# A change to a kernel

A Trainium2 kernel in raw Bass. Each change is traced through the code before it is run; then its result is given, and at the end why.

## The inputs

From the reference program:

~~~python
D_MODEL = 1024
BATCH = 1
SEQ = 256
DEPTH = 2
CHUNK = 64
Q_BLOCK = 128
MEM_LEN = 256
A_HEADS = 8
A_HEAD_DIM = 64
A_LEFT_CHUNKS = 8
A_BAND = (A_LEFT_CHUNKS + 1) * CHUNK
A_REL_MIN = -(CHUNK - 1)
A_REL_MAX = 256
A_REL_SIZE = A_REL_MAX - A_REL_MIN + 1
B_HEADS = 8
B_Q_LORA = 384
B_KV_LORA = 256
B_NOPE = 64
B_ROPE = 32
B_V = 64
ROPE_BASE = 10000.0
C_HEADS = 8
C_HEAD_DIM = 64
N_BRANCHES = 3
BRANCH_WIDTH = 512
A_COLS = 3 * A_HEADS * A_HEAD_DIM
B_COLS = B_Q_LORA + B_KV_LORA + B_ROPE
C_COLS = 3 * C_HEADS * C_HEAD_DIM
GATE_COLS = N_BRANCHES * D_MODEL
IN_COLS = A_COLS + B_COLS + C_COLS + C_HEADS + GATE_COLS
XA_HEADS = 4
XA_HEAD_DIM = 128
FFN_HIDDEN = ((8 * D_MODEL // 3 + 255) // 256) * 256
LN_EPS = 1e-5
RMS_EPS = 1e-6
CTX_LEN = 256
GRID_W = 64
A_WIDTH = 512
A_GROUPS = 4
CHUNK_2 = 128
B_QK_DIM = 64
B_V_DIM = 2 * B_QK_DIM
B_WIDTH = B_HEADS * B_V_DIM
QK_COLS = 2 * B_HEADS * B_QK_DIM
ROPE_THETA = 10000.0
C_WIDTH = 512
CONV_W = 3
N_BRANCH = 3
A_U = 0
def setup_inputs(seed=0):
    out = dict(first_inputs(seed))
    for name, value in second_inputs(seed + 1).items():
        if name != "x":
            out[name + "_2"] = value
    return out
def setup_inputs(seed=0):
    import zlib
    import numpy as np
    out = dict(_drawn_inputs(seed))
    spreads = {}
    factors = {'b_gate': 8.0,
     'b_q_norm': 8.0,
     'b_kv_norm': 8.0,
     'norm1_g_2': 4.497,
     'norm2_g_2': 18.791,
     'sgu_ln_g_2': 49.944,
     'sgu_b_2': 49.648,
     'q_norm_g_2': 29.551,
     'k_norm_g_2': 34.774,
     'lam_q1_2': 3.299,
     'lam_k1_2': 200.0,
     'lam_q2_2': 6.346,
     'lam_k2_2': 200.0,
     'subln_g_2': 200.0,
     'ffn_conv_b_2': 20.447}
    for name, (base, spread) in spreads.items():
        noise = np.random.default_rng([zlib.crc32(name.encode()), seed]).standard_normal(out[name].shape)
        drawn = base * np.exp(spread * noise) if base else spread * noise
        out[name] = __import__('jax').numpy.asarray(drawn.astype(out[name].dtype))
    for name, factor in factors.items():
        out[name] = (out[name] * factor).astype(out[name].dtype)
    return out
~~~

## The kernel

This version passes the check below. Parts that the changes do not touch are left out, as marked.

~~~python
from collections import Counter
from contextlib import ExitStack, contextmanager
import concourse.bass as bass
from concourse import mybir
F32, F32R, I32, BF16 = mybir.dt.float32, mybir.dt.float32r, mybir.dt.int32, mybir.dt.bfloat16
ALU, ACT, AX = mybir.AluOpType, mybir.ActivationFunctionType, mybir.AxisListType
P, D, T, L = 128, 1024, 256, 2
KD = D // P
CH = 512
SLOTS, UNIT = 4, 1024
FFN = 2816
NCH = FFN // 256
# ... lines 13 to 17 left out
QL, KVL, NH = 384, 256, 8
# ... lines 19 to 23 left out
C1 = dict(ident=0, ones=128, flip=256, mask=384, perm=896, invf=1024, sign=1025)
# ... lines 25 to 28 left out
class Count:
# ... lines 30 to 38 left out
    def next(self, sem, n=1, view=""):
        self.seen[(sem.name, view)] += n
        return self.value((sem.name, view))
    def ahead(self, sem, n=1, view=""):
        value = self.next(sem, n, view)
        self.seen[(sem.name, view)] -= n
        return value
    def skip(self, sem, n=1, view=""):
        self.seen[(sem.name, view)] += n
    @contextmanager
    def loop(self, count):
        me = (self.name, self.n)
        self.n += 1
        before = Counter(self.seen)
        with self.eng.Fori(0, count) as i:
            self.loops.append((i, self.strides.get(me, {})))
            yield i
            self.loops.pop()
        per = {k: v - before[k] for k, v in self.seen.items() if v != before[k]}
        self.found[me] = per
        for k, v in per.items():
            self.seen[k] = before[k] + v * count
def at(start, n):
    return slice(start, start + n) if isinstance(start, int) else bass.ds(start, n)
def build(nc, a, strides):
    found = {}
    with ExitStack() as ctx:
        def sb(name, words, dt=F32, parts=P):
            return ctx.enter_context(nc.sbuf_tensor(name, [parts, words], dt))
        x = sb("x", KD * T)
        in_hi, in_lo = sb("in_hi", KD * T, F32R), sb("in_lo", KD * T, F32R)
        Z = sb("Z", 72 * T)
        br_hi, br_lo = sb("br_hi", 16 * T, F32R), sb("br_lo", 16 * T, F32R)
# ... lines 72 to 75 left out
        probs = sb("probs", 4 * CH)
        ytok = sb("ytok", 2 * T)
        c1, c2 = sb("c1", NC1), sb("c2", NC2 + 4)
        cosE, sinE = sb("cosE", T), sb("sinE", T)
# ... lines 80 to 84 left out
        small = sb("small", 256)
# ... lines 86 to 90 left out
        lin = ctx.enter_context(nc.psum_tensor("lin", [P, 2, 2 * CH], F32))
        aux = ctx.enter_context(nc.psum_tensor("aux", [P, 4, CH], F32))
        def sem(name):
            return ctx.enter_context(nc.semaphore(name))
# ... lines 95 to 97 left out
        units_used = sem("units_used")
        x_ready = sem("x_ready")
        x_hi = sem("x_hi")
        inputs_ready = sem("inputs_ready")
# ... lines 102 to 109 left out
        proj_ready = sem("proj_ready")
        rope_in = sem("rope_in")
        rope_swap = sem("rope_swap")
        rope_done = sem("rope_done")
# ... lines 114 to 116 left out
        logf_ready = sem("logf_ready")
        f_bc = sem("f_bc")
        ftok_read = sem("ftok_read")
# ... lines 120 to 129 left out
        y_lo_done = sem("y_lo_done")
# ... lines 131 to 146 left out
        qk_ss = sem("qk_ss")
        qk_std = sem("qk_std")
        qk_norm = sem("qk_norm")
# ... lines 150 to 155 stand in the diff
        kv_landed = sem("kv_landed")
        lam_sum = sem("lam_sum")
        lam_exp = sem("lam_exp")
# ... lines 159 to 179 left out
        lin_free = [ctx.enter_context(nc.semaphore(f"lin_free{i}")) for i in range(2)]
        def zt(i, n=1):
            return Z[:, i * T:(i + n) * T]
        def zdyn(i, n=1, lo=0, hi=P):
            return Z[lo:hi, at(i * T, n * T)]
        def three(ap, n):
            return ap.rearrange("p (n t) -> p n t", n=n)
        def over(ap, n, parts=P):
            return ap.unsqueeze(1).to_broadcast([parts, n, T])
# ... lines 189 to 198 left out
        def chunk_units(unit, view, k, kn, kper, c, width=CH):
# ... lines 200 to 245 left out
        def second_units(unit, loop, l):
            k = l * KD
            for j in range(2):
                chunk_units(unit, w_in2, k, KD, 2, j * CH)
# ... lines 250 to 258 stand in the diff
            ffn_units(unit, loop, gu2, kview(a["ffn_down_2"]), l)
        def context_kv_units(unit, l):
# ... lines 261 to 273 left out
        def _(sp):
# ... lines 275 to 279 left out
            sp.dma_start(bforget[:, :], a["b_forget"].unsqueeze(0).to_broadcast([P, L * NH])).then_inc(bf_landed, 16)
# ... lines 281 to 307 left out
        def _(pool):
            t = Count(pool, "pool", strides, found)
            pool.sem_inc(lo_ready, SLOTS)
            n = [0]
            def lo_part(src):
# ... lines 313 to 315 left out
                pool.tensor_tensor(wlo[slot][:, :], raw[slot][:, :], whi[slot][:, :].bitcast(F32),
                                   ALU.subtract).then_inc(lo_ready, 1)
            def pass_slots(l):
                t.skip(raw_free, ADA_UNITS - SLOTS)
                for _ in range(SLOTS):
                    pool.wait_ge(raw_free, t.next(raw_free))
                    pool.sem_inc(lo_ready, 1)
# ... lines 323 to 325 left out
        def _(pe):
            t = Count(pe, "pe", strides, found)
            n = [0]
            ident, ones = c1[:, 0:128], c1[:, 128:256]
# ... lines 330 to 341 left out
            def feature_chunk(p, kn, kper, base=0, src=None, width=CH, tiles=((0, P), (P, P), (2 * P, P), (3 * P, P)), fresh=False):
                xh, xl = src or (in_hi, in_lo)
                pe.wait_ge(lin_free[p], t.next(lin_free[p]))
                for k0 in range(0, kn, kper):
                    if fresh and k0 in (0, KD // 2):
                        pe.wait_ge(inputs_ready, t.next(inputs_ready))
                    wh, wl = next_unit()
                    for k in range(k0, k0 + kper):
                        for j, (c, w) in enumerate(tiles):
                            c += (k - k0) * width
                            mm = product(lin[0:w, p, j * T:(j + 1) * T], wh[:, c:c + w], wl[:, c:c + w],
                                         tile(xh, base + k), tile(xl, base + k), k == 0 and j % 2 == 0, k == kn - 1)
                    mm.then_inc(units_used, 1)
# ... lines 355 to 358 left out
            def token_chunk(p, src=None):
                xh, xl = src or (in_hi, in_lo)
                pe.wait_ge(lin_free[p], t.next(lin_free[p]))
# ... lines 362 to 370 left out
            def wide(kn, src, fresh=False):
                xh, xl = src
                pe.wait_ge(lin_free[0], t.next(lin_free[0]))
                pe.wait_ge(lin_free[1], t.next(lin_free[1]))
                for k in range(kn):
                    if fresh and k in (0, KD // 2):
                        pe.wait_ge(inputs_ready, t.next(inputs_ready))
# ... lines 378 to 382 left out
            def feature_mean(out, src, ready, done):
                for k in range(KD):
                    if k % 4 == 0:
                        pe.wait_ge(ready, t.next(ready))
                    mm = pe.matmul(out, ones, src[:, k * T:(k + 1) * T], start=(k == 0), stop=(k == KD - 1))
                mm.then_inc(done, 1)
            def ffn():
                pe.wait_ge(inputs_ready, t.ahead(inputs_ready))
# ... lines 391 to 403 left out
                with t.loop(NCH // 2):
                    feature_chunk(1, KD, 2)
                    down(0)
                    feature_chunk(0, KD, 2)
                    down(1)
                pe.wait_ge(hid_lo, t.next(hid_lo))
                for k in range(2):
                    for half in range(2):
                        wh, wl = next_unit()
                        for c in range(4):
                            j = half * 4 + c
# ... lines 415 to 427 stand in the diff
                for u in units:
                    slot = n[0] % SLOTS
# ... lines 430 to 436 left out
            def modulation_trans():
                pe.wait_ge(lin_free[1], t.next(lin_free[1]))
                pe.wait_ge(mod_row, t.next(mod_row))
                for j in range(4):
                    mm = pe.matmul(lin[:, 1, 2 * j:2 * j + 2], ytok[0:2, j * P:(j + 1) * P], ident[0:2, 0:2],
                                   start=True, stop=True)
                mm.then_inc(mod_trans, 1)
            def head_fours(rows, rel=False):
                with t.loop(2) as i:
                    def scores(h):
# ... lines 447 to 454 stand in the diff
                            if rows == 64:
                                r, q = 64 * (h % 2), h // 2 * T + tt * P
                                mm = pe.matmul(out, k_st[r:r + 64, q:q + P], k_st[r:r + 64, (2 + h // 2) * T:(3 + h // 2) * T],
                                               start=True, stop=not rel)
                            else:
                                mm = pe.matmul(out, k_st[0:rows, h * T + tt * P:h * T + (tt + 1) * P],
                                               Z[0:rows, at(i * (4 * T) + (26 + h) * T, T)], start=True, stop=True)
                            if rel:
                                mm = pe.matmul(out, c1[:, C1["flip"]:C1["flip"] + P],
# ... lines 464 to 491 left out
            def head_pairs(pairs, rows, vbase, dv):
                with t.loop(pairs) as pair:
                    pe.wait_ge(y_lo_done, t.next(y_lo_done))
# ... lines 495 to 529 left out
            def first_layer():
# ... lines 531 to 541 left out
                feature_chunk(0, KD, 2)
                token_chunk(1)
                pe.wait_ge(lin_free[0], t.next(lin_free[0]))
                for k0 in range(0, KD, 4):
                    wh, wl = next_unit()
                    for k in range(k0, k0 + 4):
                        w = slice((k - k0) * NH, (k - k0 + 1) * NH)
                        for tt in range(2):
                            s = slice(k * T + tt * P, k * T + (tt + 1) * P)
# ... lines 551 to 556 stand in the diff
                    pe.wait_ge(lin_free[p], t.next(lin_free[p]))
                    for u in range(2):
                        wh, wl = next_unit()
                        for k in range(3):
                            for j in range(2):
                                c, o = k * 192 + j * 96, (2 * u + j) * T
# ... lines 563 to 568 stand in the diff
                    for u in range(2):
                        wh, wl = next_unit()
                        for k in range(2):
                            for j in range(2):
                                c, o = k * 256 + j * P, (2 * u + j) * T
                                product(lin[:, 1, o:o + T], wh[:, c:c + P], wl[:, c:c + P],
                                        tile(br_hi, 11 + k), tile(br_lo, 11 + k), k == 0 and j == 0, k == 1)
                            vh, vl = (three(w[:, k * 256:(k + 1) * 256], 2)[:, :, 64:128] for w in (wh, wl))
                            for tt in range(2):
                                s = slice((11 + k) * T + tt * P, (11 + k) * T + (tt + 1) * P)
# ... lines 579 to 614 stand in the diff
                feature_mean(aux[:, 3, 0:T], x, resid_ready, mean_ready)
                token_chunk(0, (br_hi, br_lo))
                feature_mean(aux[:, 2, 0:T], zt(32, 8), sq_ready, var_ready)
                feature_chunk(1, KD, 2, fresh=True)
                head_pairs(2, P, 28, P)
                pe.wait_ge(y_lo_done, t.ahead(y_lo_done))
                wide(4, (br_hi, br_lo))
# ... lines 622 to 639 left out
            def diff_heads(kts):
                def scores(n):
# ... lines 642 to 644 left out
                    pe.wait_ge(lin_free[tt], t.next(lin_free[tt]))
# ... lines 646 to 669 left out
            def second_layer(kts, rotate):
# ... lines 671 to 681 left out
                feature_chunk(1, KD, 2)
                qk_squares()
                for c in range(3):
                    feature_chunk(c % 2, KD, 2)
                    qk_partners(c, rotate)
                    qk_squares()
                feature_chunk(1, KD, 2)
                qk_partners(3, rotate)
                feature_chunk(0, KD, 2)
# ... lines 691 to 705 stand in the diff
                ffn()
            pe.sem_inc(raw_free, SLOTS)
            pe.sem_inc(units_used, SLOTS)
            t.skip(lo_ready, SLOTS)
# ... lines 710 to 729 left out
        def _(act):
            t = Count(act, "act", strides, found)
            n = [0]
            def hi_parts(count):
                for _ in range(count):
# ... lines 735 to 738 left out
                    act.activation(whi[slot][:, :], raw[slot][:, :], ACT.Copy).then_inc(hi_ready, 1)
# ... lines 740 to 745 left out
            def evacuate(p, units, dst, src=None, func=ACT.Copy):
                chunk_done(units)
                act.activation(dst, lin[:, p, :] if src is None else src, func).then_inc(lin_free[p], 1)
            def input_hi(dst, src):
                act.wait_ge(x_ready, t.next(x_ready))
                act.activation(dst, src, ACT.Copy).then_inc(x_hi, 1)
            def root(dst, src, done, scale, e):
                act.activation(dst, src, ACT.Sqrt, bias=eps[0:dst.shape[0], e:e + 1], scale=scale).then_inc(done, 1)
# ... lines 754 to 765 left out
            def head_fours():
                def exps(h):
# ... lines 768 to 772 left out
                    act.drain().then_inc(exp_done, 1)
                with t.loop(2):
                    exps(0)
                    for h in range(4):
# ... lines 777 to 779 left out
                        act.activation(probs[:, 2 * CH:3 * CH], aux[:, 2, :], ACT.Copy).then_inc(pt_ready, 1)
            def head_pairs(pairs):
                with t.loop(pairs):
                    for s in range(2):
                        act.wait_ge(maxed, t.next(maxed))
                        for tt in range(2):
                            c, o = 2 * s + tt, slice(s * CH + tt * T, s * CH + (tt + 1) * T)
                            act.activation(probs[:, o], aux[:, s, tt * T:(tt + 1) * T], ACT.Exp,
                                           bias=small[:, 132 + c:133 + c], accum_out=small[:, 136 + c:137 + c])
                        act.drain().then_inc(exp_done, 1)
# ... lines 790 to 807 stand in the diff
            def ffn(conv):
                def hidden(p, units):
# ... lines 810 to 818 left out
                    act.activation(br_hi[:, p * CH:(p + 1) * CH], zt(12 + 2 * p, 2), ACT.Copy).then_inc(hid_hi, 1)
# ... lines 820 to 824 left out
            def first_layer(l):
                for tt in range(2):
                    src = a["rel"][at(l * NH, NH), :]
                    win = bass.AP(src.tensor, src.offset + (129 - tt * P), [[1, P], [2 * T, NH], [1, T]])
                    act.dma_start(zt(50 + tt * NH, NH).rearrange("p (h t) -> p h t", h=NH), win).then_inc(bias_landed, 16)
# ... lines 830 to 834 left out
                act.drain()
# ... lines 836 to 843 left out
                evacuate(0, 2, small[:, 0:16], lin[:, 0, 0:16])
                act.drain().then_inc(f_raw, 1)
                act.wait_ge(f_abs, t.next(f_abs))
                act.activation(small[:, 64:80], small[:, 48:64], ACT.Exp, scale=-1.0)
                act.drain()
                act.activation(small[:, 80:96], small[:, 64:80], ACT.Ln, bias=eps[:, 2:3]).then_inc(f_log, 1)
# ... lines 850 to 855 stand in the diff
                                   ACT.Copy).then_inc(lin_free[1], 1)
                    act.activation(three2(zt(34, 4))[:, :, half * T:(half + 1) * T], three2(lin[:, 0, :])[:, :, 0:T],
                                   ACT.Copy).then_inc(lin_free[0], 1)
                act.drain().then_inc(proj_ready, 1)
                for _ in range(3):
                    head_fours()
                for sl in range(SLOTS):
# ... lines 863 to 869 stand in the diff
                consumed(8)
                evacuate(1, 4, zt(4, 4))
# ... lines 872 to 875 left out
                act.drain().then_inc(proj_ready, 1)
# ... lines 877 to 894 left out
            def qk_square(c):
                act.drain()
                act.activation(probs[:, 0:2 * CH], zt(8 + 4 * c, 4), ACT.Square).then_inc(qk_sq, 1)
# ... lines 898 to 900 left out
            def store_kv(l):
                act.drain().then_inc(v_stored, 1)
# ... lines 903 to 905 left out
            def diff_heads(kts):
                def exps(n):
                    p = n % 2
                    act.wait_ge(maxed, t.next(maxed))
                    for m in range(2):
                        i = act.activation(probs[:, (2 * p + m) * CH:(2 * p + m) * CH + kts * P],
                                           lin[:, p, m * CH:m * CH + kts * P], ACT.Exp,
                                           bias=stat(n, "minus")[:, m:m + 1], accum_out=stat(n, "total")[:, m:m + 1])
                    i.then_inc(lin_free[p], 1)
                    act.drain().then_inc(exp_done, 1)
                with t.loop(2):
                    exps(0)
                    for n in range(8):
# ... lines 919 to 921 left out
                        act.activation(probs_t[:, 0:kts * P], aux[:, 0, 0:kts * P], ACT.Copy).then_inc(pt_ready, 1)
            def second_layer(l, kts, rotate):
                act.dma_start(zt(60, 2), a["sgu_w"][at(l * P, P), :]).then_inc(sgu_landed, 16)
                act.dma_start(zt(62, 2), a["sgu_b"][at(l, 1), :].to_broadcast([P, CH])).then_inc(sgu_landed, 16)
                act.dma_start(zt(64), a["lam"][at(l, 1), :].to_broadcast([P, T])).then_inc(sgu_landed, 16)
# ... lines 927 to 930 left out
                act.activation(small[:, 18:20], small[:, 16:18], ACT.Exp).then_inc(lam_exp, 1)
                evacuate(0, 4, zt(0, 4), func=ACT.Gelu_apprx_tanh)
                evacuate(1, 4, zt(4, 4), func=ACT.Gelu_apprx_tanh)
                act.drain().then_inc(gelu_ready, 1)
# ... lines 935 to 952 left out
                act.drain().then_inc(proj_ready, 1)
                evacuate(1, 4, zt(24, 4))
                input_hi(br_hi[:, 12 * T:16 * T], zt(66, 4))
# ... lines 956 to 958 left out
                diff_heads(kts)
                if not rotate:
# ... lines 961 to 970 stand in the diff
                ffn(True)
                consumed(4)
                act.wait_ge(resid2, t.next(resid2, 2))
            for p in range(2):
                act.sem_inc(lin_free[p], 1)
            act.wait_ge(c_landed, t.next(c_landed, 16))
            act.activation(silc[:, :], silc[:, :], ACT.Silu).then_inc(silu_c, 1)
            t.skip(units_used, SLOTS, "done")
            act.dma_start(zt(66, 4), a["const_z"]).then_inc(zconst_landed, 16)
            act.dma_start(ytok[0:96, 0:T].bitcast(I32), a["positions"].to_broadcast([96, T])).then_inc(pos_landed, 16)
# ... lines 981 to 983 left out
            for table in (sinE, cosE):
                act.wait_ge(rope_ang, t.next(rope_ang))
                act.activation(table[0:96, :], probs[0:96, 0:T], ACT.Sin).then_inc(rope_sin, 1)
# ... lines 987 to 1010 left out
        def _(dve):
            t = Count(dve, "dve", strides, found)
            settle = dve.drain
            def copy(dst, src):
                return dve.tensor_scalar(dst, src, 1.0, None, ALU.mult)
            def tt_(dst, a0, b0, op):
                return dve.tensor_tensor(dst, a0, b0, op)
            def skip(units):
                t.skip(units_used, units)
            def chunk_done(units):
                dve.wait_ge(units_used, t.next(units_used, units))
            def input_lo(dst, src, hi):
                dve.wait_ge(x_hi, t.next(x_hi))
                tt_(dst, src, hi.bitcast(F32), ALU.subtract).then_inc(inputs_ready, 1)
# ... lines 1025 to 1030 left out
            def split_halves(src, scale=None, shift=None):
                for h in range(2):
                    if scale:
                        scale(h)
                        settle()
                    if h == 1:
                        input_lo(in_lo[:, half(0)], src[:, half(0)], in_hi[:, half(0)])
                    if shift:
                        shift(h)
                    settle().then_inc(x_ready, 1)
                input_lo(in_lo[:, half(1)], src[:, half(1)], in_hi[:, half(1)])
            def pair(hi, lo, i, k):
                return hi[:, i * T:(i + k) * T], lo[:, i * T:(i + k) * T]
            def residual(units, src):
                chunk_done(units)
                for p in range(2):
                    xs = x[:, half(p)]
                    if src is None:
                        dve.scalar_tensor_tensor(xs, xs, ALPHA, lin[:, p, :], ALU.mult, ALU.add).then_inc(lin_free[p], 1)
# ... lines 1050 to 1066 left out
            def head_fours(stage, vbase, mask, y, mods):
                l, part = mods
                with t.loop(2) as i:
# ... lines 1070 to 1085 left out
                    def take(b):
# ... lines 1087 to 1091 left out
                        tt_(lo, src, hi.bitcast(F32), ALU.subtract).then_inc(y_lo_done, 1)
                    def modulation_row():
                        dve.wait_ge(raw_free, t.next(raw_free, 4))
                        copy(ytok[0:2, :], lin[0:2, 0, 0:CH]).then_inc(lin_free[0], 1)
                        settle().then_inc(mod_row, 1)
                    def modulation_bias(c):
                        dve.wait_ge(mod_trans, t.next(mod_trans))
                        bias = par2_all[:, at(i * 8 + (l * NP2 + (P2["ada_b"] + part * 16 + c * 4)), 4)]
                        tt_(mods_all[:, at(i * 16 + (l * 96 + (part * 32 + c * 8)), 8)].rearrange("p (t s) -> p t s", s=2),
                            lin[:, 1, 0:8].rearrange("p (t s) -> p t s", s=2),
                            bias.unsqueeze(2).to_broadcast([P, 4, 2]), ALU.add).then_inc(lin_free[1], 1)
                    stage(i)
                    copy(three(staged_v[:, :], 2), three(zt(vbase, 4), 2)[:, :, at(i * T, T)]).then_inc(staged, 1)
# ... lines 1105 to 1116 left out
            def head_pairs(pairs, stage, dv, y):
                with t.loop(pairs) as i:
# ... lines 1119 to 1138 left out
                    hi, lo = (b[:, at(i * (w * T) + y * T, w * T)] for b in (br_hi, br_lo))
                    copy(hi, aux[:, 0, 0:w * T])
                    settle()
                    tt_(lo, aux[:, 0, 0:w * T], hi.bitcast(F32), ALU.subtract).then_inc(y_lo_done, 1)
            def stage_paired(q, k):
                def stage(i):
                    dve.tensor_scalar(k_st[:, 0:2 * T], zdyn(i * 2 + q, 2), 64 ** -0.5, None, ALU.mult)
# ... lines 1146 to 1151 stand in the diff
                dve.tensor_scalar(qd, zdyn(i * 2 + s), 128 ** -0.5, None, ALU.mult)
                return copy(kd, zdyn(i * 2 + (4 + s)))
            chunk_mask = c1[:, C1["mask"]:C1["mask"] + 2 * T]
            def mask_chunks(i, h, dst, src):
                tt_(dst, src, chunk_mask, ALU.add)
# ... lines 1157 to 1176 stand in the diff
                        par = cst[:, 16 * p:16 * p + 16]
                        copy(par, par2[:, at(j * 16 + P2["ffn_conv"], 16)])
                        settle()
# ... lines 1180 to 1183 left out
                        for c in range(4):
                            dve.tensor_scalar(o[c], u[c], w[c][:, 1:2], w[c][:, 3:4], ALU.mult, ALU.add)
# ... lines 1186 to 1193 left out
                        last.then_inc(lin_free[p], 1)
# ... lines 1195 to 1201 left out
                    tt_(h, zt(8 + 2 * p, 2), value, ALU.mult).then_inc(hid_f32, 1)
                    if conv:
                        settle()
                    else:
                        settle().then_inc(lin_free[p], 1)
                    dve.wait_ge(hid_hi, t.next(hid_hi))
                    tt_(br_lo[:, p * CH:(p + 1) * CH], h, br_hi[:, p * CH:(p + 1) * CH].bitcast(F32),
                        ALU.subtract).then_inc(hid_lo, 1)
# ... lines 1210 to 1214 left out
            def first_layer(l):
# ... lines 1216 to 1225 left out
                copy(Z[64:96, 17 * T:18 * T], Z[96:128, 17 * T:18 * T]).then_inc(rope_in, 1)
                dve.wait_ge(f_raw, t.next(f_raw))
                f, v, nv, av, ln, lf = (small[:, i:i + 16] for i in (0, 16, 32, 48, 80, 96))
                tt_(three(v, 2), three(f, 2), bforget[:, at(l * NH, NH)].unsqueeze(1).to_broadcast([P, 2, NH]), ALU.add)
                settle()
                dve.tensor_scalar(nv, v, -1.0, None, ALU.mult)
                settle()
                tt_(av, v, nv, ALU.max).then_inc(f_abs, 1)
                dve.tensor_scalar(small[:, 208:224], v, 0.0, None, ALU.min)
# ... lines 1235 to 1244 stand in the diff
                settle()
# ... lines 1246 to 1264 stand in the diff
                        dve.scalar_tensor_tensor(zt(50 + tt * NH + h), fk, small[:, 112 + tt * NH + h:113 + tt * NH + h],
                                                        zt(68 + tt), ALU.subtract, ALU.subtract)
# ... lines 1267 to 1273 stand in the diff
                head_pairs(2, stage_memory, P, 0)
                t.skip(proj_ready)
# ... lines 1276 to 1299 left out
            def gated_residual(units, gate, src):
                chunk_done(units)
                for k in range(KD):
# ... lines 1303 to 1305 left out
                    if k % 4 == 3:
                        if src is None:
                            i.then_inc(lin_free[k // 4], 1)
# ... lines 1309 to 1326 left out
            def diff_heads(kts):
                with t.loop(2) as i:
                    def stage(b):
                        for m in range(2):
# ... lines 1331 to 1333 left out
                            if kts == 4:
                                if b == 0 and m == 0:
                                    dve.wait_ge(kv_landed, t.ahead(kv_landed, 16))
# ... lines 1337 to 1344 left out
                    def combine(n):
# ... lines 1346 to 1353 left out
                        dve.scalar_tensor_tensor(p0, p1, ratio[:, 1:2], p0, ALU.mult, ALU.add).then_inc(probs_ready, 1)
# ... lines 1355 to 1368 left out
            def second_layer(l, stream, kts, rotate):
# ... lines 1370 to 1376 left out
                dve.tensor_reduce(small[:, 16:18], three(probs[:, 0:P], 2), AX.X, ALU.add).then_inc(lam_sum, 1)
# ... lines 1378 to 1409 left out
                dve.wait_ge(proj_ready, t.next(proj_ready))
# ... lines 1411 to 1442 left out
                dve.tensor_scalar(var, var, 2.0 ** 10 / P, RMS_EPS, ALU.mult, ALU.add).then_inc(yb_sum, 1)
                dve.wait_ge(yb_std, t.next(yb_std))
                dve.reciprocal(r, r)
                settle()
# ... lines 1447 to 1460 stand in the diff
                gated_residual(4, 40, aux)
            dve.memset(eps[:, 0:1], LN_EPS)
            dve.memset(eps[:, 1:2], RMS_EPS)
# ... lines 1464 to 1469 stand in the diff
            dve.wait_ge(par_landed, t.next(par_landed, 32))
            dve.wait_ge(bf_landed, t.next(bf_landed, 16))
            dve.wait_ge(const_landed, t.next(const_landed, 32))
            dve.wait_ge(x_landed, t.next(x_landed, 16))
            split_halves(x)
            dve.wait_ge(pos_landed, t.next(pos_landed, 16))
            ang, turns, r = probs[0:96, T:2 * T], probs[0:96, 2 * T:3 * T], probs[0:96, 0:T]
# ... lines 1477 to 1521 left out
def shape_constants():
    import numpy as np
    i = np.arange(P)
    c1 = np.zeros((P, NC1), np.float32)
# ... lines 1526 to 1534 left out
    c1[64:96, C1["invf"]] = np.tile(invf, 2)
# ... lines 1536 to 1553 left out
def kernel(**inputs):
# ... lines 1555 to 1560 left out
    c1, cz, c2 = shape_constants()
    one = [tiles(v[n]) for n in ("ln_mix_g", "ln_mix_b", "ln_xa_g", "ln_xa_b", "ln_ffn_g", "ln_ffn_b")]
    gate = tiles(v["b_gate"]).reshape(L, 3, P, 2, 4).transpose(0, 2, 3, 1, 4).reshape(L, P, 24)
# ... lines 1564 to 1600 left out
~~~

## The check

Each version is built for the chip and then run in the instruction-level simulator with its race detector on. The run must end, and the outputs must be finite and agree with the reference within bounds. A version can fail by a data race, a semaphore race, a deadlock, NaN or inf, wrong values, a read of memory that it has not written, or a refusal by the build. The simulator fills memory that was never written with NaN and refuses most reads of bytes that still belong to an earlier tile.

## Change 1, to the kernel above

~~~diff
--- before.py
+++ after.py
@@ -150,6 +150,8 @@
         qk_swap = sem("qk_swap")
         qk_done = sem("qk_done")
         v_stored = sem("v_stored")
+        gate_used = sem("gate_used")
+        uq_ready = sem("uq_ready")
         mod_row = sem("mod_row")
         mod_trans = sem("mod_trans")
         kv_sent = sem("kv_sent")
@@ -250,9 +252,8 @@
             for j in (0, 1, 2, 3, 6, 7, 8, 4, 5):
                 chunk_units(unit, w_in2, k, KD, 2, QK_COL + j * CH)
             mix = kview(a["w_mix_2"])
-            br = [(8, 4, 1), (12, 8, 2), (20, 4, 1)]
-            with loop(2) as d:
-                for n, (k0, kn, kper) in enumerate(br):
+            for n, k0, kn, kper in ((0, 8, 4, 1), (2, 20, 4, 1), (1, 12, 8, 2)):
+                with loop(2) as d:
                     chunk_units(unit, w_in2, k, KD, 2, d * CH + (GATE2_COL + n * D))
                     chunk_units(unit, mix, l * 24 + k0, kn, kper, d * CH)
             wide_units(unit, mix, l * 24, KD)
@@ -415,13 +416,13 @@
                             mm = product(aux[:, j // 2, (j % 2) * T:(j % 2 + 1) * T], wh[:, c * P:(c + 1) * P],
                                          wl[:, c * P:(c + 1) * P], tile(br_hi, k), tile(br_lo, k), False, k == 1)
                         mm.then_inc(units_used, 1)
-            def merge(bases, kns, ready, n):
+            def merge(branches, base, kn, ready, n):
                 with t.loop(2):
-                    for br in range(3):
+                    for br in range(branches):
                         feature_chunk(0, KD, 2)
                         if br == 0:
                             pe.wait_ge(ready, t.ahead(ready, n))
-                        feature_chunk(1, kns[br], kns[br] // 4, bases[br], (br_hi, br_lo))
+                        feature_chunk(1, kn, kn // 4, base + br * kn, (br_hi, br_lo))
             def modulation(units):
                 if units[0] == 0:
                     pe.wait_ge(lin_free[0], t.next(lin_free[0]))
@@ -447,8 +448,6 @@
                         if h == 0:
                             if rel:
                                 pe.wait_ge(bias_landed, t.ahead(bias_landed, 32))
-                                pe.wait_ge(rope_done, t.ahead(rope_done))
-                                pe.wait_ge(ftok_read, t.ahead(ftok_read))
                             pe.wait_ge(staged, t.next(staged))
                         for tt in range(2):
                             out = aux[:, h % 2, tt * T:(tt + 1) * T]
@@ -551,6 +550,10 @@
                             mm = token_product(lin[:, 0, tt * NH:(tt + 1) * NH], in_hi[:, s], in_lo[:, s], wh[:, w], wl[:, w],
                                                k == 0 and tt == 0, k == KD - 1)
                     mm.then_inc(units_used, 1)
+                perm = c1[:, C1["perm"]:C1["perm"] + P]
+                pe.wait_ge(rope_in, t.next(rope_in))
+                pe.matmul(aux[0:96, 2, 0:T], perm[0:96, 0:96], Z[0:96, 17 * T:18 * T],
+                          start=True, stop=True).then_inc(rope_swap, 1)
                 pe.wait_ge(inputs_ready, t.next(inputs_ready))
                 for half in range(2):
                     p = 1 - half
@@ -563,6 +566,26 @@
                                 mm = product(lin[0:96, p, o:o + T], wh[:, c:c + 96], wl[:, c:c + 96],
                                              tile(br_hi, 8 + k), tile(br_lo, 8 + k), k == 0 and j == 0, k == 2)
                         mm.then_inc(units_used, 1)
+                pe.wait_ge(logf_ready, t.next(logf_ready))
+                pe.wait_ge(lin_free[0], t.next(lin_free[0]))
+                pe.wait_ge(lin_free[1], t.next(lin_free[1]))
+                logf = small[:, 96:112]
+                for tt in range(2):
+                    for j in range(2):
+                        pe.matmul(aux[:, 3, tt * NH:(tt + 1) * NH], zt(66 + j)[:, tt * P:(tt + 1) * P],
+                                  logf[:, j * NH:(j + 1) * NH], start=(j == 0), stop=(j == 1))
+                for h in range(NH):
+                    for j in range(2):
+                        mm = pe.matmul(lin[:, h // 4, (h % 4) * T:(h % 4 + 1) * T],
+                                       logf[:, j * NH + h:j * NH + h + 1].to_broadcast([P, P]), zt(66 + j),
+                                       start=(j == 0), stop=(j == 1))
+                mm.then_inc(f_bc, 1)
+                pe.wait_ge(uq_ready, t.next(uq_ready))
+                pe.wait_ge(rope_done, t.next(rope_done))
+                pe.wait_ge(ftok_read, t.next(ftok_read))
+                for i in range(4):
+                    pe.matmul(aux[0:96, i, :], perm[0:96, 0:96], Z[0:96, (18 + 2 * i) * T:(20 + 2 * i) * T],
+                              start=True, stop=True).then_inc(rope_swap, 1)
                 for half in range(2):
                     pe.wait_ge(lin_free[1], t.next(lin_free[1]))
                     pe.wait_ge(lin_free[0], t.next(lin_free[0]))
@@ -579,36 +602,12 @@
                                 mm = token_product(lin[:, 0, tt * CH + u * P:tt * CH + (u + 1) * P],
                                                    br_hi[:, s], br_lo[:, s], vh, vl, k == 0 and u == 0, k == 1)
                         mm.then_inc(units_used, 1)
-                pe.wait_ge(logf_ready, t.next(logf_ready))
-                pe.wait_ge(lin_free[0], t.next(lin_free[0]))
-                pe.wait_ge(lin_free[1], t.next(lin_free[1]))
-                logf = small[:, 96:112]
-                for tt in range(2):
-                    for j in range(2):
-                        pe.matmul(aux[:, 3, tt * NH:(tt + 1) * NH], zt(66 + j)[:, tt * P:(tt + 1) * P],
-                                  logf[:, j * NH:(j + 1) * NH], start=(j == 0), stop=(j == 1))
-                for h in range(NH):
-                    for j in range(2):
-                        mm = pe.matmul(lin[:, h // 4, (h % 4) * T:(h % 4 + 1) * T],
-                                       logf[:, j * NH + h:j * NH + h + 1].to_broadcast([P, P]), zt(66 + j),
-                                       start=(j == 0), stop=(j == 1))
-                mm.then_inc(f_bc, 1)
-                perm = c1[:, C1["perm"]:C1["perm"] + P]
-                pe.wait_ge(rope_in, t.next(rope_in))
-                pe.matmul(aux[0:96, 2, 0:T], perm[0:96, 0:96], Z[0:96, 17 * T:18 * T],
-                          start=True, stop=True).then_inc(rope_swap, 1)
-                with t.loop(4) as i:
-                    pe.wait_ge(rope_done, t.next(rope_done))
-                    pe.matmul(aux[0:96, 2, :], perm[0:96, 0:96], zdyn(i * 2 + 18, 2, 0, 96),
-                              start=True, stop=True).then_inc(rope_swap, 1)
                 head_fours(64, True)
                 t.skip(bias_landed, 32)
-                t.skip(rope_done)
-                t.skip(ftok_read)
                 head_fours(96)
                 head_fours(64)
                 t.skip(lo_ready, SLOTS)
-                merge((0, 4, 8), (4, 4, 4), y_lo_done, 1)
+                merge(3, 0, 4, y_lo_done, 1)
                 wide(KD, (in_hi, in_lo), True)
                 pe.wait_ge(inputs_ready, t.next(inputs_ready))
                 feature_chunk(1, KD, 2, 0, (br_hi, br_lo))
@@ -691,15 +690,15 @@
                 token_chunk(1)
                 token_chunk(0)
                 diff_heads(kts)
+                merge(1, 0, 4, inputs_ready, 2)
+                merge(1, 12, 4, inputs_ready, 2)
                 pe.wait_ge(yb_norm, t.next(yb_norm))
-                pe.wait_ge(lin_free[0], t.next(lin_free[0]))
-                pe.wait_ge(lin_free[1], t.next(lin_free[1]))
                 for h in range(NH):
                     for tt in range(2):
-                        mm = pe.transpose(lin[:, h // 4, (h % 4) * T + tt * P:(h % 4) * T + (tt + 1) * P],
-                                          Z[:, tt * 4 * T + h * P:tt * 4 * T + (h + 1) * P], ident)
+                        c = h % 2 * T + tt * P
+                        mm = pe.transpose(aux[:, h // 2, c:c + P], Z[:, tt * 4 * T + h * P:tt * 4 * T + (h + 1) * P], ident)
                 mm.then_inc(yb_trans, 1)
-                merge((0, 4, 12), (4, KD, 4), inputs_ready, 3)
+                merge(1, 4, KD, inputs_ready, 3)
                 t.skip(inputs_ready, 3)
                 wide(KD, (in_hi, in_lo), True)
                 feature_mean(aux[:, 3, 0:T], zt(0, 8), sq_ready, var_ready)
@@ -790,18 +789,20 @@
                     for s in range(2):
                         act.wait_ge(trans_done, t.next(trans_done))
                         act.activation(probs[:, (2 + s) * CH:(3 + s) * CH], aux[:, 2, :], ACT.Copy).then_inc(pt_ready, 1)
-            def gates(bias):
+            def gates(branches, base, bias=False):
                 with t.loop(2):
                     if bias:
                         act.wait_ge(gate_bias, t.next(gate_bias))
-                    for br in range(3):
+                    for br in branches:
                         chunk_done(4)
+                        g = base + 4 * br
                         if bias:
                             for j in range(4):
-                                i = act.activation(zt(4 * br + j), lin[:, 0, j * T:(j + 1) * T], ACT.Sigmoid,
+                                i = act.activation(zt(g + j), lin[:, 0, j * T:(j + 1) * T], ACT.Sigmoid,
                                                    bias=gbias[:, 4 * br + j:4 * br + j + 1])
                         else:
-                            i = act.activation(zt(4 * br, 4), lin[:, 0, :], ACT.Sigmoid)
+                            act.wait_ge(gate_used, t.next(gate_used))
+                            i = act.activation(zt(base, 4), lin[:, 0, :], ACT.Sigmoid)
                         i.then_inc(lin_free[0], 1)
                         act.drain().then_inc(gates_ready, 1)
                         consumed(4)
@@ -850,6 +851,7 @@
                 for half in range(2):
                     p = 1 - half
                     evacuate(p, 2, Z[0:96, (18 + 4 * half) * T:(22 + 4 * half) * T], lin[0:96, p, :])
+                act.drain().then_inc(uq_ready, 1)
                 for half in range(2):
                     act.wait_ge(units_used, t.next(units_used, 2, "done"))
                     act.activation(Z[0:64, (26 + 4 * half) * T:(30 + 4 * half) * T], lin[0:64, 1, :],
@@ -863,7 +865,7 @@
                     t.skip(landed[sl], 16 * ADA_UNITS // SLOTS)
                 hi_parts(SLOTS)
                 act.dma_start(zt(20, 8), a["mem_t"]).then_inc(mem_landed, 16)
-                gates(True)
+                gates((0, 1, 2), 0, True)
                 halves_hi(zt(40, 8))
                 act.wait_ge(mem_landed, t.next(mem_landed, 16))
                 act.activation(br_hi[:, 0:8 * T], zt(20, 8), ACT.Copy).then_inc(x_hi, 1)
@@ -961,10 +963,12 @@
                     act.wait_ge(kv_sent, t.next(kv_sent, 16))
                 act.wait_ge(yb_sum, t.next(yb_sum))
                 act.activation(small[:, 176:192], small[:, 160:176], ACT.Sqrt, scale=2.0 ** -16).then_inc(yb_std, 1)
+                gates((0,), 32)
+                gates((2,), 32)
                 act.wait_ge(yb_trans, t.next(yb_trans))
-                act.activation(br_hi[:, 4 * T:12 * T], lin[:, :, :].rearrange("p a b -> p (a b)"), ACT.Copy,
+                act.activation(br_hi[:, 4 * T:12 * T], aux[:, :, :].rearrange("p a b -> p (a b)"), ACT.Copy,
                                scale=small[:, 20:21]).then_inc(yb_hi, 1)
-                gates(False)
+                gates((1,), 32)
                 halves_hi(zt(12, 8))
                 consumed(8)
                 rms_squares(True)
@@ -1146,6 +1150,7 @@
                     copy(k_st[:, 2 * T:4 * T], zdyn(i * 2 + k, 2))
                 return stage
             def stage_latent(i):
+                dve.wait_ge(proj_ready, t.ahead(proj_ready))
                 dve.tensor_scalar(k_st[0:96, :], zdyn(i * 4 + 18, 4, 0, 96), 96 ** -0.5, None, ALU.mult)
             def stage_memory(i, s, qd, kd):
                 dve.wait_ge(proj_ready, t.ahead(proj_ready))
@@ -1157,20 +1162,23 @@
             def mask_forget(i, h, dst, src):
                 bias = three(zt(50, 16), 2)[:, :, at(i * (4 * T) + h * T, T)]
                 tt_(three(dst, 2), three(src, 2), bias, ALU.subtract)
-            def merge(acc, tmp):
+            def merge(branches, base, acc, tmp, bias=False):
                 with t.loop(2) as d:
-                    if acc == 40:
+                    if bias:
                         copy(gbias[:, :], par1[:, at(d * 12 + P1["b_gate"], 12)]).then_inc(gate_bias, 1)
                     out = zdyn(d * 4 + acc, 4)
-                    for br in range(3):
+                    for br in branches:
                         dve.wait_ge(gates_ready, t.next(gates_ready))
                         chunk_done(8)
-                        tt_(out if br == 0 else zt(tmp, 4), lin[:, 1, :], zt(4 * br, 4), ALU.mult).then_inc(lin_free[1], 1)
-                        settle()
+                        gate = zt(base + 4 * br, 4) if bias else zt(base, 4)
+                        tt_(out if br == 0 else zt(tmp, 4), lin[:, 1, :], gate, ALU.mult).then_inc(lin_free[1], 1)
+                        if bias:
+                            settle()
+                        else:
+                            settle().then_inc(gate_used, 1)
                         if br:
                             tt_(out, out, zt(tmp, 4), ALU.add)
                             settle()
-                split_halves(zt(acc, 8))
             def ffn(conv):
                 def hidden(p, units, j):
                     if conv:
@@ -1235,10 +1243,7 @@
                 settle()
                 dve.wait_ge(f_log, t.next(f_log))
                 tt_(lf, small[:, 208:224], ln, ALU.subtract).then_inc(logf_ready, 1)
-                dve.wait_ge(f_bc, t.next(f_bc))
-                copy(small[:, 112:128], aux[:, 3, 0:16]).then_inc(ftok_read, 1)
                 dve.wait_ge(rope_swap, t.next(rope_swap))
-                dve.wait_ge(proj_ready, t.next(proj_ready))
                 kr = Z[64:96, 17 * T:18 * T]
                 tt_(probs[64:96, 0:T], aux[64:96, 2, 0:T], sinE[64:96, :], ALU.mult)
                 tt_(probs[64:96, T:2 * T], kr, cosE[64:96, :], ALU.mult)
@@ -1246,19 +1251,23 @@
                 tt_(kr, probs[64:96, 0:T], probs[64:96, T:2 * T], ALU.add).then_inc(rope_done, 1)
                 settle()
                 dve.tensor_scalar(three(Z[64:96, 26 * T:34 * T], NH), over(kr, NH, 32), 1.0, None, ALU.mult)
-                with t.loop(4) as i:
-                    q = zdyn(i * 2 + 18, 2, 0, 96)
-                    tt_(three(probs[0:96, CH:2 * CH], 2), three(q, 2), over(cosE[0:96, :], 2, 96), ALU.mult)
-                    dve.wait_ge(rope_swap, t.next(rope_swap))
-                    tt_(three(probs[0:96, 0:CH], 2), three(aux[0:96, 2, :], 2), over(sinE[0:96, :], 2, 96), ALU.mult)
-                    settle()
-                    tt_(q, probs[0:96, 0:CH], probs[0:96, CH:2 * CH], ALU.add).then_inc(rope_done, 1)
-                    settle()
+                settle()
+                dve.wait_ge(f_bc, t.next(f_bc))
+                copy(small[:, 112:128], aux[:, 3, 0:16]).then_inc(ftok_read, 1)
                 copy(zt(12, 4), lin[:, 0, :]).then_inc(lin_free[0], 1)
                 copy(zt(16, 2), lin[:, 1, 0:2 * T])
                 copy(zt(70, 2), lin[:, 1, 2 * T:4 * T]).then_inc(lin_free[1], 1)
+                for i in range(4):
+                    q = Z[0:96, (18 + 2 * i) * T:(20 + 2 * i) * T]
+                    dve.wait_ge(rope_swap, t.next(rope_swap))
+                    tt_(three(probs[0:96, 0:CH], 2), three(aux[0:96, i, :], 2), over(sinE[0:96, :], 2, 96), ALU.mult)
+                    tt_(three(probs[0:96, CH:2 * CH], 2), three(q, 2), over(cosE[0:96, :], 2, 96), ALU.mult)
+                    settle()
+                    tt_(q, probs[0:96, 0:CH], probs[0:96, CH:2 * CH], ALU.add)
+                    settle()
                 head_fours(stage_paired(0, 4), 8, mask_chunks, 0, (l, 0))
                 head_fours(stage_latent, 34, mask_chunks, 4, (l, 1))
+                t.skip(proj_ready)
                 for tt in range(2):
                     for h in range(NH):
                         fk = zt(12 + h if h < 6 else 64 + h)
@@ -1267,7 +1276,8 @@
                 settle()
                 head_fours(stage_paired(38, 42), 46, mask_forget, 8, (l, 2))
                 skip(40)
-                merge(40, 36)
+                merge((0, 1, 2), 0, 40, 36, True)
+                split_halves(zt(40, 8))
                 input_lo(br_lo[:, 0:8 * T], zt(20, 8), br_hi[:, 0:8 * T])
                 residual(8, None)
                 layer_norm(P1["ln_mix_g"], P1["ln_mix_b"], aux[:, 3, 0:T])
@@ -1447,14 +1457,17 @@
                 tt_(r, r, ok, ALU.mult)
                 settle()
                 tt_(y, y, r.unsqueeze(2).to_broadcast([P, 16, P]), ALU.mult).then_inc(yb_norm, 1)
+                skip(44)
+                merge((0,), 32, 12, 24)
+                merge((2,), 32, 12, 24)
                 dve.wait_ge(yb_hi, t.next(yb_hi))
                 for p in range(2):
                     o = slice((4 + 4 * p) * T, (8 + 4 * p) * T)
-                    dve.scalar_tensor_tensor(br_lo[:, o], lin[:, p, :], small[:, 20:21], br_hi[:, o].bitcast(F32),
-                                             ALU.mult, ALU.subtract).then_inc(lin_free[p], 1)
+                    src = aux[:, 2 * p:2 * p + 2, :].rearrange("p a b -> p (a b)")
+                    dve.scalar_tensor_tensor(br_lo[:, o], src, small[:, 20:21], br_hi[:, o].bitcast(F32), ALU.mult, ALU.subtract)
                 settle().then_inc(inputs_ready, 1)
-                skip(44)
-                merge(12, 24)
+                merge((1,), 32, 12, 24)
+                split_halves(zt(12, 8))
                 gated_residual(8, 16, None)
                 rms_modulate(1, 24)
                 ffn(True)
@@ -1464,6 +1477,7 @@
             dve.memset(eps[:, 2:4], 1.0)
             dve.memset(zero_w[:, :], 0.0)
             settle().then_inc(setup_done, 1)
+            dve.sem_inc(gate_used, 1)
             dve.sem_inc(y_lo_done, 1)
             t.skip(units_used, SLOTS)
             t.skip(raw_free, SLOTS)
~~~

### Trace

1. Hunks in diff order.
- Semaphores `gate_used` and `uq_ready` are added.
- `second_units` streams the gate/mix units branch by branch, in order 0, 2, 1, with `d` inside.
- PE `merge` takes `branches, base, kn`.
- PE `head_fours` loses its `rope_done` and `ftok_read` waits.
- PE `first_layer`: the kr swap moves ahead of the uq projection. The logf block and four rope matmuls into aux banks 0..3 move between uq and the KV projection.
- PE `second_layer`: branches 0 and 2 merge before the y transposes, which move from `lin` to `aux`.
- ACT `gates` is parameterised. `uq_ready` is incremented, and `yb_hi` reads `aux`.
- DVE: `stage_latent` waits `proj_ready`; merge is parameterised; the rope section is reordered; the yb section reads `aux`; `gate_used` is seeded with 1.

2. Does the weight order match its consumer? The old list gave n=0:(8,4,1), n=1:(12,8,2), n=2:(20,4,1). The new tuples carry the same values, in order 0, 2, 1. PE runs `merge(1, 0, 4..)`, `merge(1, 12, 4..)`, `merge(1, 4, KD..)`. Each trip takes 4 gate units, then 4/1, 4/1 or 8/2 = 4 mix units. ACT's `chunk_done(4)`/`consumed(4)` and DVE's `chunk_done(8)` agree. `skip(44)` only moves across code that uses no units. The br_hi bases 0, 12, 4 fit: y is written at `br_hi[:, 4 * T:12 * T]`.

3. First-layer merge: bases 0+4·br = 0, 4, 8, as before. Gates go to `zt(0/4/8, 4)` and the bias column is still 4·br+j. `split_halves(zt(40, 8))` now stands at the caller. Nothing changes in effect.

4. Does the kr swap at its early place hang? PE waits `rope_in`, which DVE raises before its `f_raw` wait. PE has already issued the forget projection, on which `f_raw` rests. The lines leading up to `rope_in` on DVE are left out. The printed ones hold no dependence on the uq projection. `perm` is defined before both uses.

5. Cycle hunt over the moved first-layer block. ACT emits `f_log` before the uq evacuations; DVE turns it into `logf_ready`. DVE then waits `rope_swap` #1 (PE, before uq), raises `rope_done`, and waits `f_bc`. PE reaches `f_bc` after `logf_ready` and both `lin_free`, which the two uq evacuations raise. PE then waits `uq_ready` (ACT drain, after those evacuations), `rope_done`, and `ftok_read` (DVE, just after `f_bc`). ACT's next wait is on KV units, after all of these. Every arrow points backward, so no cycle.

6. `lin_free` balance. Old: KV half 0 took uq's increments, half 1 took KV's, logf took KV's last, and DVE's copies fed what follows. New: logf takes uq's, KV half 0 takes DVE's (`copy(zt(12, 4)..)` and `copy(zt(70, 2)..)`), half 1 takes KV half 0's, and the rest takes KV half 1's. Each half has one increment per wait. ACT's KV increment cannot come before DVE's, since PE's KV matmuls wait for DVE's. No two increments compete for one wait.

7. PSUM banks. `lin` is 2×4 KiB (four banks) and `aux` is four banks. The logf matmuls write aux 3 while DVE may read aux 2 for kr: different banks. The four rope matmuls write aux 0..3 after `rope_done` (raised on the add that follows a `settle()` after the aux 2 read) and after `ftok_read` (raised by the aux 3 read itself). DVE reads bank i after increment i while PE writes bank i+1, so the two stay on separate banks.

8. Is the rope data ordered? Z tiles 18..25 come from ACT, then `uq_ready`, PE, and `rope_swap`; DVE's cosine product now follows that wait. In-place q writes for i happen after matmul i has completed; matmul i+1 reads tiles 20+2i onward. `copy(zt(16, 2)..)` overwrites kr in tile 17: its DVE reads end at the added `settle()`, and PE's read ended at `rope_swap` #1. Counts: rope_swap 5 against 5; rope_done 1 against 1; ftok_read 1 against 1.

9. The removed `head_fours` waits: who protects aux 0 and 1 from the first scores? PE waits `staged`, raised by DVE after the last rope iteration and its `settle()`. That covers every rope read.

10. DVE's `proj_ready` wait moved into `stage_latent`. Does `stage_paired(0, 4)`, with `zt(8, 4)`, now read ACT data unguarded? The left-out ACT lines hold those evacuations. PE places the projections ahead of the forget matmuls, and ACT's `act.drain().then_inc(f_raw, 1)` follows the forget evacuation. DVE waits `f_raw`, so tiles 0..11 are covered, as are 38..49 if evacuated there too; those also follow `proj_ready` by program order.

Latent reads: `ahead(proj_ready)` on both trips has one value, and `t.skip(proj_ready)` books it. `stage(i)` runs before the copy of `zt(34, 4)`. PE reads K tiles 26..33 after `staged`, hence after ACT's rows 0:64 and DVE's rows 64:96.

11. Second layer, gate buffer `zt(32, 4)`. First trip: ACT waits `gate_used` 1, met by `dve.sem_inc(gate_used, 1)`. Trip n waits n, and DVE has raised n after n−1 uses. Six waits meet six increments per layer, so the seed persists. Earlier readers of tile 32: ACT has passed `yb_sum`, which follows DVE's head work; `chunk_done(4)` puts PE's past too. DVE's remaining yb work touches y (tiles 0..7) and small. Choosing 32 rather than 0 matters, as PE transposes tiles 0..7 later.

12. Accumulation: br 0 writes `out` at 12..19 for both d; br 2 and then 1 go through tmp `zt(24, 4)` and add. `merge((0,))` finishes both trips before `merge((2,))` starts. KV stores that might still read those tiles are waited by `kv_sent` on ACT before the gates, and DVE follows through `gates_ready`.

13. `inputs_ready`: PE waits ahead 2, 2, 3, then skips 3. The old code waited 3 at this point, and the third is the yb `settle()`. Nothing printed between `yb_norm` and it raises another, so the first two precede `yb_norm` on DVE. Would PE starve at 2? No. DVE waits `yb_hi` only after its merges for 0 and 2, which need nothing from the transposes. ACT likewise reaches `yb_trans` after both gate loops.

14. Transposes into aux: offset (h//2)·512+(h%2)·256+tt·128 = h·256+tt·128, the old layout. ACT reads 2048 columns; DVE reads 1024 per p, matching `o`. Earlier DVE readers of aux ended before `yb_norm`. DVE reads after `yb_hi`, so ACT and DVE do not overlap in a bank; the Trainium skill's PSUM page says even two such reads collide. The next aux write follows the third `inputs_ready`, behind a settle. The two dropped PE `lin_free` waits match the two dropped DVE increments.

15. Weighing: no fault follows from the printed lines. The riskiest new access is the unguarded `stage_paired(0, 4)` read, closed by the drain carrying `f_raw`; next is `zt(32, 4)`, closed by `gate_used`. Left-out lines around the latent normalisation and tile tenancy leave some doubt. The forecast is a pass.

Verdict before the run: it passes the check (chance of passing: 82 in 100).

### Result

The version passed the check.

## Why change 1 passed

A near version failed with a data race:

~~~text
RaceCondition: Single-core race (core 0)
WRITE(Z) without proper synchronization with prior op READ(Z) which is DVE instruction #973, but this WRITE is only synchronized with DVE instructions through #969.
Prior Instruction I-18168 : DVE TensorTensor out=[dt.float32@Z_set:R[DVE_tmp_18177][[18432, 128], [1, 1024]]] in=[dt.float32@lin_set+1024:[[2048, 128], [1, 1024]], dt.float32@Z_set+8192:[[18432, 128], [1, 1024]]] op=AluOpType.mult  update:S[lin_free1]++1
[cut]
~~~

From that version to this one:

~~~diff
--- before.py
+++ after.py
@@ -151,4 +151,5 @@
         qk_done = sem("qk_done")
         v_stored = sem("v_stored")
+        gate_used = sem("gate_used")
         uq_ready = sem("uq_ready")
         mod_row = sem("mod_row")
@@ -801,5 +802,6 @@
                                                    bias=gbias[:, 4 * br + j:4 * br + j + 1])
                         else:
-                            i = act.activation(zt(g, 4), lin[:, 0, :], ACT.Sigmoid)
+                            act.wait_ge(gate_used, t.next(gate_used))
+                            i = act.activation(zt(base, 4), lin[:, 0, :], ACT.Sigmoid)
                         i.then_inc(lin_free[0], 1)
                         act.drain().then_inc(gates_ready, 1)
@@ -1169,6 +1171,10 @@
                         dve.wait_ge(gates_ready, t.next(gates_ready))
                         chunk_done(8)
-                        tt_(out if br == 0 else zt(tmp, 4), lin[:, 1, :], zt(base + 4 * br, 4), ALU.mult).then_inc(lin_free[1], 1)
-                        settle()
+                        gate = zt(base + 4 * br, 4) if bias else zt(base, 4)
+                        tt_(out if br == 0 else zt(tmp, 4), lin[:, 1, :], gate, ALU.mult).then_inc(lin_free[1], 1)
+                        if bias:
+                            settle()
+                        else:
+                            settle().then_inc(gate_used, 1)
                         if br:
                             tt_(out, out, zt(tmp, 4), ALU.add)
@@ -1472,4 +1478,5 @@
             dve.memset(zero_w[:, :], 0.0)
             settle().then_inc(setup_done, 1)
+            dve.sem_inc(gate_used, 1)
             dve.sem_inc(y_lo_done, 1)
             t.skip(units_used, SLOTS)
~~~

The likeliest break was reuse of the gate tile. In the kernel before the change, trip d=1 rewrote `zt(0, 4)` only after PE had run the last branch's mix chunk of d=0. That chunk waited for `lin_free[1]` from branch 1's multiply, itself later in DVE order than branch 0's read.

With one branch per loop, PE computes the d=1 gate chunk right after the d=0 mix chunk. It waits for `lin_free[0]`, which ACT raises, and nothing ahead of ACT's d=1 write waits for DVE's d=0 multiply.

The near version's message names a DVE multiply reading `lin_set+1024`, which is `lin[:, 1, :]`, and `Z_set+8192`. 8192/256 is tile 32, so this is branch 0's gate read. The unnamed writer is likely ACT's Sigmoid into `zt(g, 4)` on the next trip.

In this version `act.wait_ge(gate_used, t.next(gate_used))` precedes that write. DVE raises the semaphore with `settle().then_inc(gate_used, 1)` after the read, and one seed lets the first write through. Each second layer has three merges of two trips: six waits, six increments. The same wait covers all three branches sharing `zt(base, 4)`.

The deciding rule, that a tile may be rewritten only after its other-engine reader is ordered before the write, comes from the message.

On a chip. No chip run of this version is shown, and a pass in the simulator leaves that open.

The trace in hindsight. The forecast was right. Step 11 decided it: "Trip n waits n, and DVE has raised n after n−1 uses" holds, seed included, and six against six recounts. It did not say why the old `lin_free` chain stopped covering the reuse, and step 15 ranked the `stage_paired(0, 4)` read above it. Step 10 rested on left-out ACT evacuations; step 13 on left-out places for the first two `inputs_ready` increments; step 12 on left-out KV stores, without saying that the printed `kv_sent` wait is made only under `if not rotate:`; step 4 on left-out DVE lines. The simulator pass settles those doubts for the checker's run only.

To carry over. When a loop over several branches is split into one loop per branch, check whether a buffer's reuse was ordered only through a later branch's semaphore wait, and count the wait and increment that replace it, seed included.
